# A change to a kernel

A Trainium2 kernel in Tile for eight cores. Each change is traced through the code before it is run; then its result is given, and at the end why.

## The inputs

From the reference program:

~~~python
D_MODEL = 1024
BATCH = 1
SEQ = 1024
DEPTH = 1
CHUNK = 64
CONV_WIDTH = 512
CONV_GROUPS = 8
CONV_TAPS = 3
N_HEADS = 8
HEAD_DIM = 64
ATTN_WIDTH = N_HEADS * HEAD_DIM
D_FF = 4 * D_MODEL
Q_BLOCK = 128
N_MOD = 6
EPS = 1e-6
IN_COLS = 3 * CONV_WIDTH + 3 * ATTN_WIDTH + 2 * D_MODEL
kernel_name = "hybrid_shortconv_stickbreaking_block"
_drawn_inputs = setup_float32
def setup_float32(seed: int = 0) -> dict:
    key = jax.random.key(0)
    ks = jax.random.split(key, 16)
    f32 = jnp.float32
    L, D = DEPTH, D_MODEL
    def nrm(k, shape, fan_in):
        return jax.random.normal(k, shape, f32) * (fan_in ** -0.5)
    def gain(k):
        return 1.0 + 0.05 * jax.random.normal(k, (L, D), f32)
    return {
        "x": jax.random.normal(ks[0], (BATCH, SEQ, D), f32),
        "c": jax.random.normal(ks[1], (BATCH, D), f32),
        "w_ada": nrm(ks[2], (L, D, N_MOD * D), D) * 0.5,
        "b_ada": 0.01 * jax.random.normal(ks[3], (L, N_MOD * D), f32),
        "g_pre_mix": gain(ks[4]),
        "g_post_mix": gain(ks[5]),
        "g_pre_mlp": gain(ks[6]),
        "g_post_mlp": gain(ks[7]),
        "w_in": nrm(ks[8], (L, D, IN_COLS), D),
        "conv_w": nrm(ks[9], (L, CONV_TAPS, CONV_WIDTH), CONV_TAPS),
        "w_proj_conv": nrm(ks[10], (L, CONV_WIDTH, D), CONV_WIDTH),
        "w_proj_attn": nrm(ks[11], (L, ATTN_WIDTH, D), ATTN_WIDTH),
        "w_out": nrm(ks[12], (L, D, D), D),
        "w_mlp_in": nrm(ks[13], (L, D, D_FF), D),
        "w_mlp_out": nrm(ks[14], (L, D_FF, D), D_FF),
    }
def setup_float32(seed=0):
    import zlib
    import numpy as np
    out = dict(_drawn_inputs(seed))
    spreads = {}
    factors = {'b_ada': 3.55, 'g_post_mlp': 2.777}
    for name, (base, spread) in spreads.items():
        noise = np.random.default_rng([zlib.crc32(name.encode()), seed]).standard_normal(out[name].shape)
        drawn = base * np.exp(spread * noise) if base else spread * noise
        out[name] = __import__('jax').numpy.asarray(drawn.astype(out[name].dtype))
    for name, factor in factors.items():
        out[name] = (out[name] * factor).astype(out[name].dtype)
    return out
def setup_inputs():
    return {k: jnp.asarray(v).astype(jnp.bfloat16) for k, v in setup_float32(0).items()}
~~~

## The kernel

This version passes the check below. Lines that stand in the diff are not repeated here, as marked.

~~~python
from contextlib import ExitStack
import numpy as np
from concourse import mybir, bass
import concourse.tile as tile
from concourse.libnrt import PhysicalAddress, get_dma_mask_from_physical, logical_to_physical_core_id
ACT = mybir.ActivationFunctionType
ALU = mybir.AluOpType
AX = mybir.AxisListType
BF = mybir.dt.bfloat16
F32 = mybir.dt.float32
ET = mybir.EngineType
G8 = [list(range(8))]
SH = ("core_a", "core_b", "hbm")
EPS = 1e-6
NEG = 30000.0
def input_shard_spec():
    return {
        "x": (None, SH, None),
        "w_ada": (None, SH, None),
        "c": (None, SH),
        "conv_w": (None, None, SH),
    }
def _consts():
    j = np.arange(128)[:, None]
    m = np.arange(128)[None, :]
    ident = (j == m).astype(np.float32)
    ntri = -(j >= m).astype(np.float32)
    nones = -np.ones((128, 128), np.float32)
    mask = np.where(j >= m, -NEG, 0.0).astype(np.float32)
    return np.concatenate([ident, ntri, nones, mask], axis=1).astype(mybir.dt.np(BF))
def _parity():
    r = np.arange(8)[:, None] % 2
    return np.repeat(r, 128, axis=1).astype(np.float32).astype(mybir.dt.np(BF))
def kernel(tc, ins, outs):
    nc = tc.nc
    x_in = ins["x"][0]
    out = outs[0][0]
    pid = nc.partition_id()
    es = ExitStack()
    with es:
        sb = es.enter_context(tc.sbuf_pool(name="sb", bufs=1))
        ps = es.enter_context(tc.psum_pool(name="ps", bufs=1))
        es1 = ExitStack()
# ... lines 44 to 54 stand in the diff
        nc.sync.dma_start(out=xr[:], in_=x_in)
        cT = small("cT", 1, BF)
        nc.scalar.dma_start(out=cT[:], in_=ins["c"][:, :].rearrange("b p -> p b"))
        wada = s1.tile([128, 6144], BF, name="wada")
        wa_in = ins["w_ada"][0]
        nc.scalar.dma_start(out=wada[:, 0:2048], in_=wa_in[:, 0:2048])
        cst = sb.tile([128, 512], BF, name="cst")
        ctab = nc.inline_tensor(_consts(), name="consts_tab")
        ptab = nc.inline_tensor(_parity(), name="parity_tab")
        nc.sync.dma_start(out=cst[:], in_=ctab[:])
        ident = cst[:, 0:128]
        ntri = cst[:, 128:256]
        nones = cst[:, 256:384]
        maskb = cst[:, 384:512]
        prm = s1.tile([128, 128], BF, name="prm")
        nc.vector.memset(prm[:], 0.0)
        prm2 = s1.tile([128, 128], BF, name="prm2")
# ... lines 72 to 79 stand in the diff
        wcol(4)
# ... lines 81 to 87 stand in the diff
            tc.add_manual_dep(d.ins, inst.ins.name, mybir.DependencyInfo(mybir.DependencyClass.Sync, mybir.DependencyReason.DATA), reason=why)
        def bulk(dst, src):
            d = nc.sync.dma_start(out=dst, in_=src)
            while gates:
                after(d, gates.pop(), "gate")
            if len(chain) >= 2:
                after(d, chain[-2], "throttle")
            chain.append(d)
        mhalf = small("mhalf")
        nc.gpsimd.memset(mhalf[:], -0.5)
        def rsqrt(r, m):
            e = sb.tile([128, 1], F32, name="rse", tag="rse", bufs=4)
            nc.gpsimd.tensor_scalar(e[:], m[:], EPS, None, ALU.add)
            nc.gpsimd.tensor_tensor(r[:], e[:], mhalf[:], ALU.pow)
        mgA = sb.tile([128, 8, 16], F32, name="mgA")
        mgB = sb.tile([128, 8, 32], F32, name="mgB")
        hTa = s1.tile([128, 8, 4, 128], BF, name="hTa")
        hTb = s1.tile([128, 8, 4, 128], BF, name="hTb")
        tG = sb.tile([128, 8, 2, 128], BF, name="tG")
        Ec = sb.tile([128, 8, 128], BF, name="Ec")
        Ea = sb.tile([128, 8, 128], BF, name="Ea")
        junk = s1.tile([128, 1024], BF, name="junk")
        ssx = small("ssx")
        nc.scalar.activation(junk[:], xr[:], ACT.Square, scale=1.0 / 32.0, accum_out=ssx[:])
        rsx = small("rsx")
        rsqrt(rsx, ssx)
# ... lines 114 to 120 stand in the diff
        for j in range(16):
            nc.tensor.matmul(mpA[:, j:j + 1], lhsT=wada[:, j * 128:(j + 1) * 128], rhs=cT[:], start=True, stop=True)
        xp = tp_tile("xp")
        xT = s1.tile([128, 8, 128], BF, name="xT")
        for k in range(8):
            nc.tensor.transpose(xp[:, k, :], xh[:, k * 128:(k + 1) * 128], ident)
        nc.vector.tensor_copy(xT[:, 0:4, :], xp[:, 0:4, :])
        nc.scalar.copy(xT[:, 4:8, :], xp[:, 4:8, :])
        msA = small("msA", 16)
        nc.vector.tensor_copy(msA[:], mpA[:, 0:16])
        prmT_ps = mm_tile("prmT_ps")
        nc.tensor.matmul(prmT_ps[:, 0:128], lhsT=prm[:], rhs=ident, start=True, stop=True)
        prmT = small("prmT", 128)
        nc.vector.tensor_copy(prmT[:], prmT_ps[:, 0:128])
        cs = ExitStack()
        cc = cs.enter_context(tc.collective(replica_groups=G8, shared_outs=[mgA[:], hTa[:], hTb[:], mgB[:], tG[:], Ec[:], Ea[:]], sems=7))
        sA, sXa, sXb, sB, sC, sAt, sG = cc.sems
        iA = cc.remote_dma_broadcast_einops(mgA[:], msA[:], remote_sem=sA, repeat="R p f -> S p R f")
        iXa = cc.remote_dma_broadcast_einops(hTa[:].rearrange("p r k t -> p r (k t)"), xT[:, 0:4, :].rearrange("p k t -> p (k t)"), remote_sem=sXa, repeat="R p f -> S p R f")
        iXb = cc.remote_dma_broadcast_einops(hTb[:].rearrange("p r k t -> p r (k t)"), xT[:, 4:8, :].rearrange("p k t -> p (k t)"), remote_sem=sXb, repeat="R p f -> S p R f")
        hold()
        cc.wait_inc(sA, iA, acquire=[mgA[:]])
        keep_warm(12)
        def mod_sum(mg, lo, n, nm):
            md = small("md" + nm, n)
            nc.vector.tensor_reduce(md[:], mg[:].rearrange("p r j -> p j r"), axis=AX.X, op=ALU.add)
            nc.vector.tensor_tensor(md[:], md[:], prmT[:, lo:lo + n], ALU.add)
            return md
        md1 = mod_sum(mgA, 0, 16, "a")
        gs1 = small("gs1", 8)
        nc.vector.scalar_tensor_tensor(gs1[:], md1[:, 8:16], 1.0, prmT[:, 48:56], ALU.add, ALU.mult)
        sh1 = small("sh1", 8, BF)
        nc.vector.tensor_copy(sh1[:], md1[:, 0:8])
        cc.wait_inc(sXa, iXa, acquire=[hTa[:]])
        cc.wait_inc(sXb, iXb, acquire=[hTb[:]])
        wt = s1.tile([128, 8, 640], BF, name="wt")
        def wscale(k, lo, hi, act=False):
            if act:
                nc.scalar.activation(wt[:, k, lo:hi], wraw[:, k, lo:hi], ACT.Copy, scale=gs1[:, k:k + 1])
            else:
# ... lines 161 to 166 stand in the diff
        nc.sync.dma_start(out=prm2[0:8, :], in_=ins["g_pre_mlp"][0].rearrange("(j p) -> j p", p=128))
        nc.sync.dma_start(out=prm2[8:16, :], in_=ins["g_post_mix"][0].rearrange("(j p) -> j p", p=128))
        nc.sync.dma_start(out=prm2[16:24, :], in_=ins["g_post_mlp"][0].rearrange("(j p) -> j p", p=128))
        for i in range(2):
            nc.sync.dma_start(out=prm2[32:35, 64 * i:64 * i + 64], in_=ins["conv_w"][0])
        nc.sync.dma_start(out=prm2[36:37, :], in_=ptab[bass.ds(pid, 1), :])
        bulk(wada[:, 2048:4096], wa_in[:, 2048:4096])
        bulk(wada[:, 4096:6144], wa_in[:, 4096:6144])
        wpc = sb.tile([128, 4, 1024], BF, name="wpc")
        wpa = sb.tile([128, 4, 1024], BF, name="wpa")
        wo = sb.tile([128, 8, 1024], BF, name="wo")
        for dst, nm in ((wpc, "w_proj_conv"), (wpa, "w_proj_attn")):
            for h in range(2):
                bulk(dst[:, 2 * h:2 * h + 2, :], ins[nm][0][256 * h:256 * (h + 1), :].rearrange("(s p) n -> p s n", p=128))
        for h in range(4):
            bulk(wo[:, 2 * h:2 * h + 2, :], ins["w_out"][0][256 * h:256 * (h + 1), :].rearrange("(k p) n -> p k n", p=128))
        w1 = ins["w_mlp_in"][0]
        w2 = ins["w_mlp_out"][0]
        NG = 8
        wis, wos = [], []
        def load_group(g, pool, bufs):
            a = pool.tile([128, 8, 512], BF, name="wi", tag="w8", bufs=bufs)
            b = pool.tile([128, 4, 1024], BF, name="wmo", tag="w8", bufs=bufs)
            for h in range(2):
                bulk(a[:, 4 * h:4 * h + 4, :], w1[512 * h:512 * (h + 1), g * 512:(g + 1) * 512].rearrange("(k p) n -> p k n", p=128))
            for h in range(2):
                bulk(b[:, 2 * h:2 * h + 2, :], w2[g * 512 + 256 * h:g * 512 + 256 * (h + 1), :].rearrange("(k p) n -> p k n", p=128))
            wis.append(a)
            wos.append(b)
        load_group(0, sb, 4)
        load_group(1, sb, 4)
        pb = mm_tile("pb")
        bias = small("bias", 5)
        bq = small("bq")
        bg = small("bg", 2)
        def biasmm(gs):
            for g in gs:
                for k in range(8):
                    nc.tensor.matmul(pb[:, g:g + 1], lhsT=wraw[:, k, g * 128:(g + 1) * 128], rhs=sh1[:, k:k + 1], start=(k == 0), stop=(k == 7))
            nc.vector.tensor_copy(bias[:, gs[0]:gs[-1] + 1], pb[:, gs[0]:gs[-1] + 1])
        def hx(k, c):
            t = hTa if k < 4 else hTb
            return t[:, 4 * c:4 * c + 4, k % 4, :]
        def proj(p, g, c, ks):
            for k in ks:
                nc.tensor.matmul(p[:], lhsT=wt[:, k, g * 128:(g + 1) * 128], rhs=hx(k, c), start=(k == 0), stop=(k == 7))
        qT = s1.tile([64, 1024], BF, name="qT")
        kT = s1.tile([64, 1024], BF, name="kT")
        vT = s1.tile([128, 1024], BF, name="vT")
        vN = s1.tile([128, 8, 128], BF, name="vN")
        bS = s1.tile([128, 512], BF, name="bS")
        uS = s1.tile([128, 1024], BF, name="uS")
# ... lines 219 to 243 stand in the diff
        m_even = small("m_even")
# ... lines 245 to 321 stand in the diff
            for lo, gcol, sc in ((0, 8, 0.5), (24, 16, 1.0)):
                v = small("v%d" % gcol, 8)
                nc.vector.scalar_tensor_tensor(v[:], md2[:, lo:lo + 8], sc, prmT2[:, gcol:gcol + 8], ALU.mult, ALU.mult)
                D = s1.tile([128, 8, 128], BF, name="D", tag="D", bufs=2)
                for j in range(8):
# ... lines 327 to 333 stand in the diff
                p = mm_tile("pv")
# ... lines 335 to 386 stand in the diff
        Ea2 = sb.tile([128, 4, 128], BF, name="Ea2")
        for e2, e in ((Ec2, Ec), (Ea2, Ea)):
            ev = e[:].rearrange("p (s two) f -> p s two f", two=2)
            nc.vector.tensor_tensor(e2[:], ev[:, :, 0, :], ev[:, :, 1, :], ALU.add)
        r1 = bvec(Ds[0], "1")
        r2 = bvec(Ds[1], "2")
        sh2 = mods[0][:, 8:16]
        es1.close()
        s2 = es.enter_context(tc.sbuf_pool(name="s2", bufs=1, reuse_waits="tile"))
# ... lines 396 to 402 stand in the diff
            return p
        m1 = s2.tile([128, 2, 512], BF, name="m1")
        m2 = s2.tile([128, 2, 512], BF, name="m2")
        mT = s2.tile([128, 8, 128], BF, name="mT")
        pyc = [ymm(Ec2, wpc, h) for h in range(2)]
        pya = [ymm(Ea2, wpa, h) for h in range(2)]
        def r3(ap):
            return ap.rearrange("p (k t) -> p k t", k=4)
        def gate(h, i):
            return tG[:, 4 * i + 2 * h:4 * i + 2 * h + 2, :, :].rearrange("p r j t -> p (r j) t")
        for h in range(2):
            nc.vector.scalar_tensor_tensor(r3(m1[:, h, :]), gate(h, 0), 1.0, r3(pyc[h][:]), ALU.add, ALU.mult)
        for h in range(2):
# ... lines 416 to 422 stand in the diff
                    nc.tensor.matmul(pm[h][:], lhsT=mT[:, k, :], rhs=wo[:, k, H[h]], start=(k == 0), stop=(k == 7))
        um = s2.tile([128, 1024], F32, name="um", tag="um")
        x1 = s2.tile([128, 1024], F32, name="x1")
        jk2 = s2.tile([128, 512], BF, name="jk2")
# ... lines 427 to 470 stand in the diff
            rl = s2.tile([128, 512], BF, name="rl", tag="rl", bufs=2)
            nc.scalar.activation(rl[:], p[:], ACT.Relu)
            f = s2.tile([128, 512], BF, name="ff", tag="ff", bufs=2)
            nc.vector.tensor_tensor(f[:], rl[:], rl[:], ALU.mult)
            ffs.append(f)
        def mlp_out(g):
            for j in range(4):
                for h in range(2):
                    nc.tensor.matmul(pf[h][:], lhsT=ffs[g][:, j * 128:(j + 1) * 128], rhs=wos[g][:, j, H[h]], start=(g == 0 and j == 0), stop=(g == NG - 1 and j == 3))
        mlp_in(0)
        for g in range(1, NG):
            if g == 2:
                load_group(7, sb, 4)
            mlp_in(g)
            mlp_out(g - 1)
        mlp_out(NG - 1)
        uf = s2.tile([128, 1024], F32, name="uf", tag="um")
        res = s2.tile([128, 1024], BF, name="res")
        for h in range(2):
            nc.vector.tensor_tensor(uf[:, H[h]], pf[h][:], r2[:, H[h]], ALU.mult)
        sqf = small("sqf", 2)
        for h in range(2):
            nc.scalar.activation(jk[:], pf[h][:], ACT.Square, scale=1.0 / 32.0, accum_out=sqf[:, h:h + 1])
        fin = [sb.tile([128, 8, 512], BF, name="fin", tag="w8", bufs=4) for _ in range(2)]
        cf = es.enter_context(tc.collective(replica_groups=G8, shared_outs=[fin[0][:], fin[1][:]], sems=2))
        rf = small("rf")
        sf = small("sf")
        nc.gpsimd.tensor_scalar(sf[:], sqf[:, 0:1], sqf[:, 1:2], EPS, ALU.add, ALU.add)
        nc.gpsimd.tensor_tensor(rf[:], sf[:], mhalf[:], ALU.pow)
        outr = out.rearrange("(r p) f -> p r f", p=128)
        for h in range(2):
            nc.vector.scalar_tensor_tensor(res[:, H[h]], uf[:, H[h]], rf[:], x1[:, H[h]], ALU.mult, ALU.add)
            nc.sync.dma_start(out=outr[:, 0, H[h]], in_=res[:, H[h]])
        for arm in tc.SwitchCoreId([ET.Pool, ET.SP], n=256):
            me = arm.logical % 8
            base = arm.logical - me
            root = logical_to_physical_core_id(base, arm.pa.node_id, trn_type="TRN2")
            tgt = PhysicalAddress.from_phys(root)
            mask = get_dma_mask_from_physical(arm.pa.phys, tgt.phys)
            if me == 0:
                cf.wait_entry_barrier(synchronizes=[fin[0][:], fin[1][:]])
                inc = sum(bin(get_dma_mask_from_physical(logical_to_physical_core_id(base + r, arm.pa.node_id, trn_type="TRN2"), tgt.phys)).count("1") for r in range(1, 8))
                for h in range(2):
                    cf.wait_inc(cf.sems[h], inc, acquire=[fin[h][:]])
                    nc.sync.dma_start(out=outr[:, 1:8, H[h]], in_=fin[h][:, 1:8, :])
            else:
                for h in range(2):
                    cf.remote_dma(fin[h][:, me, :], res[:, H[h]], remote_sem=cf.sems[h], pid=tgt.pnc, routing_id=tgt.rid, dma_engine_mask=mask)
~~~

## The check

Each version is built for the chip and then run in the instruction-level simulator with its race detector on. The run must end, and the outputs must be finite and agree with the reference within bounds. A version can fail by a data race, a semaphore race, a deadlock, NaN or inf, wrong values, a read of memory that it has not written, or a refusal by the build. The simulator fills memory that was never written with NaN and refuses most reads of bytes that still belong to an earlier tile. Tile gives a tile its slot at its first write; tiles of one tag take their slots in the order in which the code first writes them, while other ready work may be reordered; a deadlock over slots is found when the kernel is built.

## Change 1, to the kernel above

~~~diff
--- before.py
+++ after.py
@@ -44,11 +44,13 @@
         s1 = es1.enter_context(tc.sbuf_pool(name="s1", bufs=1))
         es.enter_context(tc.manual_schedule(engines={ET.PE, ET.Activation, ET.DVE, ET.Pool, ET.SP}))
         def mm_tile(name):
-            return ps.tile([128, 512], F32, name=name, tag="mm", bufs=5)
+            return ps.tile([128, 512], F32, name=name, tag="mm", bufs=2)
+        def zz_tile(name):
+            return ps.tile([128, 512], F32, name=name, tag="zz", bufs=4)
         def tp_tile(name):
             return ps.tile([128, 8, 128], BF, name=name, tag="tp", bufs=1)
         def acc_tile(name):
-            return ps.tile([128, 512], F32, name=name, tag="acc", bufs=2)
+            return ps.tile([128, 512], F32, name=name, tag="acc", bufs=1)
         def small(name, n=1, dt=F32):
             return sb.tile([128, n], dt, name=name)
         xr = sb.tile([128, 1024], BF, name="xr")
@@ -72,8 +74,11 @@
         nc.vector.memset(prm2[:], 0.0)
         w_in = ins["w_in"][0]
         wraw = s1.tile([128, 8, 640], BF, name="wraw")
+        gates = []
         def wcol(s):
-            nc.sync.dma_start(out=wraw[:, :, 64 * s:64 * s + 64], in_=w_in[:, bass.ds(pid * 64 + 512 * s, 64)].rearrange("(k p) n -> p k n", p=128))
+            d = nc.sync.dma_start(out=wraw[:, :, 64 * s:64 * s + 64], in_=w_in[:, bass.ds(pid * 64 + 512 * s, 64)].rearrange("(k p) n -> p k n", p=128))
+            while gates:
+                after(d, gates.pop(), "gate")
         wcol(3)
         nc.sync.dma_start(out=prm[0:48, :], in_=ins["b_ada"][0].rearrange("(j p) -> j p", p=128))
         nc.sync.dma_start(out=prm[48:56, :], in_=ins["g_pre_mix"][0].rearrange("(j p) -> j p", p=128))
@@ -81,7 +86,6 @@
         wcol(2)
         wcol(5)
         chain = []
-        gates = []
         def hold():
             gates.append(nc.gpsimd.nop())
         def after(d, inst, why):
@@ -114,7 +118,7 @@
         xh = s1.tile([128, 1024], BF, name="xh")
         nc.vector.tensor_scalar(xh[:], xr[:], rsx[:], None, ALU.mult)
         def keep_warm(n, w=512):
-            warm = mm_tile("warm")
+            warm = acc_tile("warm")
             for _ in range(n):
                 nc.tensor.matmul(warm[:, 0:w], lhsT=ident, rhs=cst[:, 0:w], start=True, stop=True)
         mpA = mm_tile("mpA")
@@ -161,6 +165,8 @@
                 nc.vector.tensor_scalar(wt[:, k, lo:hi], wraw[:, k, lo:hi], gs1[:, k:k + 1], None, ALU.mult)
         for k in range(8):
             wscale(k, 128, 384, act=(k % 4 == 2))
+        dsp = small("dsp")
+        nc.scalar.activation(dsp[:], mhalf[:], ACT.Softplus)
         wcol(0)
         wcol(1)
         nc.sync.dma_start(out=wraw[:, :, 384:640], in_=w_in[:, bass.ds(pid * 256 + 3072, 256)].rearrange("(k p) n -> p k n", p=128))
@@ -219,25 +225,30 @@
         vc = s1.tile([128, 514], BF, name="vc")
         nc.vector.memset(vc[0:64, 0:2], 0.0)
         H = [slice(0, 512), slice(512, 1024)]
-        p1 = [mm_tile("p1"), None]
-        p2 = [mm_tile("p2"), None]
+        p1 = [None, None]
+        p2 = [None, None]
         for c in range(2):
-            if c:
-                p1[1], p2[1] = acc_tile("p1"), acc_tile("p2")
+            p1[c], p2[c] = zz_tile("p1"), zz_tile("p2")
             proj(p1[c], 1, c, range(0, 4))
             proj(p2[c], 2, c, range(0, 4))
         biasmm([1, 2])
         nc.vector.tensor_scalar(bq[:], bias[:, 1:2], 0.125, None, ALU.mult)
+        def u_evac(c):
+            nc.vector.tensor_scalar(uS[64:128, H[c]], p1[c][0:64, :], bias[0:64, 1:2], None, ALU.add)
+        def v_evac(c):
+            nc.vector.tensor_scalar(vT[64:128, H[c]], p2[c][64:128, :], bias[64:128, 2:3], None, ALU.add)
         for c in range(2):
             proj(p1[c], 1, c, range(4, 8))
             nc.scalar.activation(qT[:, H[c]], p1[c][64:128, :], ACT.Identity, bias=bq[64:128, :], scale=0.125)
             proj(p2[c], 2, c, range(4, 8))
             nc.vector.tensor_scalar(kT[:, H[c]], p2[c][0:64, :], bias[0:64, 2:3], None, ALU.add)
+            if c == 0:
+                u_evac(0)
+                v_evac(0)
+        u_evac(1)
+        v_evac(1)
         prmT2_ps = tp_tile("prmT2_ps")
         nc.tensor.transpose(prmT2_ps[:, 0, :], prm2[:], ident)
-        for c in range(2):
-            nc.vector.tensor_scalar(vT[64:128, H[c]], p2[c][64:128, :], bias[64:128, 2:3], None, ALU.add)
-            nc.vector.tensor_scalar(uS[64:128, H[c]], p1[c][0:64, :], bias[0:64, 1:2], None, ALU.add)
         prmT2 = small("prmT2", 128)
         nc.vector.tensor_copy(prmT2[:], prmT2_ps[:, 0, :])
         m_odd = prmT2[:, 36:37]
@@ -245,77 +256,74 @@
         nc.vector.tensor_scalar(m_even[:], m_odd, -1.0, 1.0, ALU.mult, ALU.add)
         for k in range(8):
             wscale(k, 0, 128)
-        biasmm([0])
-        sp = {}
-        def qlo(i, c):
-            return max(0, 128 * (i - 4 * c))
-        def zmm(p, i, c, first_only):
-            lo = qlo(i, c)
-            diag = i >= 4 * c
-            nc.tensor.matmul(p[:, lo:512], lhsT=kT[:, i * 128:(i + 1) * 128], rhs=qT[:, c * 512 + lo:(c + 1) * 512], start=True, stop=first_only and not diag)
-            if diag:
-                nc.tensor.matmul(p[:, lo:lo + 128], lhsT=ident, rhs=maskb, start=False, stop=first_only)
-        Ss = {}
-        def softplus(i, c):
-            p = mm_tile("pz")
-            zmm(p, i, c, True)
-            lo = qlo(i, c)
-            s = s1.tile([128, 512], BF, name="sp", tag="sp", bufs=12)
-            nc.scalar.activation(s[:, lo:512], p[:, lo:512], ACT.Softplus)
-            sp[i, c] = s
-        def running(i, c):
-            last = 4 * c + 3
-            if i == last - 1:
-                Ss[i, c] = sp[last, c]
-            elif i < last - 1:
-                S = s1.tile([128, 512], BF, name="S", tag="S", bufs=10)
-                lo, lo2 = qlo(i + 1, c), qlo(i + 2, c)
-                if lo2 > lo:
-                    nc.vector.tensor_copy(S[:, lo:lo2], sp[i + 1, c][:, lo:lo2])
-                nc.vector.tensor_tensor(S[:, lo2:512], Ss[i + 1, c][:, lo2:512], sp[i + 1, c][:, lo2:512], ALU.add)
-                Ss[i, c] = S
-        for i in (3, 2, 1, 0):
-            softplus(i, 0)
-            running(i, 0)
-        vp = tp_tile("vp")
-        for t in range(8):
-            nc.tensor.transpose(vp[:, t, 0:64], vT[64:128, t * 128:(t + 1) * 128], ident[64:128, 64:128])
-        nc.vector.tensor_scalar(vN[:, :, 0:64], vp[:, :, 0:64], m_even[:], None, ALU.mult)
-        nc.vector.tensor_scalar(vN[:, :, 64:128], vp[:, :, 0:64], m_odd, None, ALU.mult)
-        p0 = [None, None]
-        for c in range(2):
-            p0[c] = acc_tile("p0")
-            for n, i in enumerate((7, 6, 5, 4) if c == 0 else (3, 2, 1, 0)):
-                softplus(i, 1)
-                proj(p0[c], 0, c, range(2 * n, 2 * n + 2))
-                running(i, 1)
-            P = slice(64 * c, 64 * c + 64)
-            nc.vector.scalar_tensor_tensor(vc[P, 2:514], p0[c][64:128, :], bias[64:128, 0:1], uS[64:128, H[c]], ALU.add, ALU.mult)
-            nc.vector.tensor_scalar(bS[P, :], p0[c][0:64, :], bias[0:64, 0:1], None, ALU.add)
-        mpB = mm_tile("mpB")
-        for j in range(32):
-            nc.tensor.matmul(mpB[:, j:j + 1], lhsT=wada[:, (16 + j) * 128:(17 + j) * 128], rhs=cT[:], start=True, stop=True)
-        msB = small("msB", 32)
-        nc.vector.tensor_copy(msB[:], mpB[:, 0:32])
-        iB = cc.remote_dma_broadcast_einops(mgB[:], msB[:], remote_sem=sB, repeat="R p f -> S p R f")
-        nc.vector.tensor_copy(vc[64:128, 0:2], vc[0:64, 512:514])
-        ya = s1.tile([128, 512], BF, name="ya")
-        yb = s1.tile([128, 512], BF, name="yb")
-        nc.vector.tensor_scalar(ya[:], vc[:, 2:514], prmT2[:, 34:35], None, ALU.mult)
-        nc.vector.scalar_tensor_tensor(yb[:], vc[:, 1:513], prmT2[:, 33:34], ya[:], ALU.mult, ALU.add)
-        nc.vector.scalar_tensor_tensor(ya[:], vc[:, 0:512], prmT2[:, 32:33], yb[:], ALU.mult, ALU.add)
-        nc.vector.tensor_tensor(yb[:], ya[:], bS[:], ALU.mult)
-        oC = s1.tile([128, 1024], BF, name="oC")
-        for c in range(2):
-            P = slice(64 * c, 64 * c + 64)
-            nc.vector.tensor_scalar(oC[0:64, H[c]], yb[P, :], m_even[P, :], None, ALU.mult)
-            nc.vector.tensor_scalar(oC[64:128, H[c]], yb[P, :], m_odd[P, :], None, ALU.mult)
-        iC = cc.remote_dma_broadcast_einops(Ec[:], oC[:].rearrange("p (s f) -> p s f", s=8), remote_sem=sC, rearrange="R p S f -> S p R f")
-        cc.wait_inc(sB, iB, acquire=[mgB[:]])
         ones = small("ones", 128, BF)
         nc.vector.memset(ones[:], 1.0)
+        oC = s1.tile([128, 1024], BF, name="oC")
+        tg = s1.tile([128, 8, 2, 128], BF, name="tg")
+        msB = small("msB", 32)
+        incs = {}
+        tanhs = []
+        def f_vp():
+            vp = tp_tile("vp")
+            for t in range(8):
+                nc.tensor.transpose(vp[:, t, 0:64], vT[64:128, t * 128:(t + 1) * 128], ident[64:128, 64:128])
+            nc.vector.tensor_scalar(vN[:, :, 0:64], vp[:, :, 0:64], m_even[:], None, ALU.mult)
+            nc.vector.tensor_scalar(vN[:, :, 64:128], vp[:, :, 0:64], m_odd, None, ALU.mult)
+        def f_modb():
+            mpB = mm_tile("mpB")
+            for j in range(32):
+                nc.tensor.matmul(mpB[:, j:j + 1], lhsT=wada[:, (16 + j) * 128:(17 + j) * 128], rhs=cT[:], start=True, stop=True)
+            nc.vector.tensor_copy(msB[:], mpB[:, 0:32])
+            incs["B"] = cc.remote_dma_broadcast_einops(mgB[:], msB[:], remote_sem=sB, repeat="R p f -> S p R f")
+            cc.wait_inc(sB, incs["B"], acquire=[mgB[:]])
+        p0 = [None, None]
+        def f_p0(c, n):
+            def run():
+                if n == 0:
+                    p0[c] = mm_tile("p0")
+                proj(p0[c], 0, c, range(2 * n, 2 * n + 2))
+                if n == 3:
+                    P = slice(64 * c, 64 * c + 64)
+                    nc.vector.scalar_tensor_tensor(vc[P, 2:514], p0[c][64:128, :], bias[64:128, 0:1], uS[64:128, H[c]], ALU.add, ALU.mult)
+                    nc.vector.tensor_scalar(bS[P, :], p0[c][0:64, :], bias[0:64, 0:1], None, ALU.add)
+                    if c == 1:
+                        conv_taps()
+            return run
+        def conv_taps():
+            nc.vector.tensor_copy(vc[64:128, 0:2], vc[0:64, 512:514])
+            ya = s1.tile([128, 512], BF, name="ya")
+            yb = s1.tile([128, 512], BF, name="yb")
+            nc.vector.tensor_scalar(ya[:], vc[:, 2:514], prmT2[:, 34:35], None, ALU.mult)
+            nc.vector.scalar_tensor_tensor(yb[:], vc[:, 1:513], prmT2[:, 33:34], ya[:], ALU.mult, ALU.add)
+            nc.vector.scalar_tensor_tensor(ya[:], vc[:, 0:512], prmT2[:, 32:33], yb[:], ALU.mult, ALU.add)
+            nc.vector.tensor_tensor(yb[:], ya[:], bS[:], ALU.mult)
+            for c in range(2):
+                P = slice(64 * c, 64 * c + 64)
+                nc.vector.tensor_scalar(oC[0:64, H[c]], yb[P, :], m_even[P, :], None, ALU.mult)
+                nc.vector.tensor_scalar(oC[64:128, H[c]], yb[P, :], m_odd[P, :], None, ALU.mult)
+            incs["C"] = cc.remote_dma_broadcast_einops(Ec[:], oC[:].rearrange("p (s f) -> p s f", s=8), remote_sem=sC, rearrange="R p S f -> S p R f")
+        def f_wg():
+            biasmm([3, 4])
+            nc.vector.tensor_scalar(bg[:], bias[:, 3:5], 0.5, None, ALU.mult)
+            for k in range(8):
+                wscale(k, 384, 640)
+        pgs = {}
+        def f_pg(c, i, n):
+            def run():
+                if n == 0:
+                    pgs[c, i] = mm_tile("pg")
+                proj(pgs[c, i], 3 + i, c, range(2 * n, 2 * n + 2))
+                if n == 3:
+                    tanhs.append((c, i))
+            return run
+        def flush_tanh():
+            while tanhs:
+                c, i = tanhs.pop(0)
+                nc.scalar.activation(tg[:, 4 * c:4 * c + 4, i, :], pgs[c, i][:].rearrange("p (s t) -> p s t", s=4), ACT.Tanh, bias=bg[:, i:i + 1], scale=0.5)
         Ds = []
+        mods = []
         gs2 = small("gs2", 8)
+        vcol2 = small("vcol2", 8)
         def modvecs():
             md2 = mod_sum(mgB, 16, 32, "b")
             nc.vector.scalar_tensor_tensor(gs2[:], md2[:, 16:24], 1.0, prmT2[:, 0:8], ALU.add, ALU.mult)
@@ -327,7 +335,6 @@
                     nc.vector.tensor_scalar(D[:, j, :], ident, v[:, j:j + 1], None, ALU.mult)
                 Ds.append(D)
             mods.append(md2)
-        mods = []
         def bvec(D, nm):
             r = sb.tile([128, 1024], F32, name="r" + nm)
             for h in range(2):
@@ -335,52 +342,94 @@
                 nc.tensor.matmul(p[:], lhsT=ones[:], rhs=D[:, 4 * h:4 * h + 4, :].rearrange("p a b -> p (a b)"), start=True, stop=True)
                 nc.vector.tensor_copy(r[:, H[h]], p[:])
             return r
-        for k in range(8):
-            wscale(k, 384, 640)
+        fillers = [f_vp, lambda: biasmm([0])] + [f_p0(c, n) for c in range(2) for n in range(4)]
+        fillers += [f_modb, f_wg]
+        fillers += [f_pg(c, i, n) for c in range(2) for i in range(2) for n in range(4)]
+        def fill(n):
+            for _ in range(n):
+                if fillers:
+                    fillers.pop(0)()
+        sp, Ss, zs, ats, po = {}, {}, {}, {}, {}
         oS = s1.tile([128, 1024], BF, name="oS")
-        po = {}
-        pend = []
-        def av(a, i, c):
+        zcol = small("zcol", 128, BF)
+        nc.vector.memset(zcol[:], 0.0)
+        def qlo(i, c):
+            return max(0, 128 * (i - 4 * c))
+        def zt(i, c):
+            p = zz_tile("pz")
             lo = qlo(i, c)
-            nc.tensor.matmul(po[c][:, lo:512], lhsT=vN[:, i, :], rhs=a[:, lo:512], start=(i == 0), stop=(i == 4 * c + 3))
-            if i == 4 * c + 3:
-                nc.vector.tensor_copy(oS[:, H[c]], po[c][:])
-        def block2(i, c):
+            diag = i >= 4 * c
+            nc.tensor.matmul(p[:, lo:512], lhsT=kT[:, i * 128:(i + 1) * 128], rhs=qT[:, c * 512 + lo:(c + 1) * 512], start=True, stop=not diag)
+            if diag:
+                nc.tensor.matmul(p[:, lo:lo + 128], lhsT=ident, rhs=maskb, start=False, stop=True)
+            s = s1.tile([128, 512], BF, name="sp", tag="sp", bufs=8)
+            nc.scalar.activation(s[:, lo:512], p[:, lo:512], ACT.Softplus)
+            zs[i, c], sp[i, c] = p, s
             last = 4 * c + 3
+            if i == last - 1:
+                Ss[i, c] = sp[last, c]
+            elif i < last - 1:
+                S = s1.tile([128, 512], BF, name="S", tag="S", bufs=6)
+                l1, l2 = qlo(i + 1, c), qlo(i + 2, c)
+                if l2 > l1:
+                    nc.vector.tensor_copy(S[:, l1:l2], sp[i + 1, c][:, l1:l2])
+                nc.vector.tensor_tensor(S[:, l2:512], Ss[i + 1, c][:, l2:512], sp[i + 1, c][:, l2:512], ALU.add)
+                Ss[i, c] = S
+        def tri(i, c):
+            p = zs[i, c]
             lo = qlo(i, c)
-            if i == 0:
-                po[c] = acc_tile("po")
-            p = mm_tile("pc")
-            zmm(p, i, c, False)
-            nc.tensor.matmul(p[:, lo:512], lhsT=ntri, rhs=sp[i, c][:, lo:512], start=False, stop=(i == last))
+            last = 4 * c + 3
+            nc.tensor.matmul(p[:, lo:512], lhsT=ntri, rhs=sp[i, c][:, lo:512], start=False, stop=(i == last), skip_group_check=True)
             if i < last:
                 l1 = qlo(i + 1, c)
-                nc.tensor.matmul(p[:, l1:512], lhsT=nones, rhs=Ss[i, c][:, l1:512], start=False, stop=True)
+                nc.tensor.matmul(p[:, l1:512], lhsT=nones, rhs=Ss[i, c][:, l1:512], start=False, stop=True, skip_group_check=True)
             a = s1.tile([128, 512], BF, name="aT", tag="aT", bufs=4)
             nc.scalar.activation(a[:, lo:512], p[:, lo:512], ACT.Exp)
-            pend.append((a, i, c))
-            if len(pend) > 2:
-                av(*pend.pop(0))
-        for c in range(2):
-            for i in range(4 * c + 4):
-                block2(i, c)
-                if c == 1 and i == 1:
-                    modvecs()
-        biasmm([3, 4])
-        nc.vector.tensor_scalar(bg[:], bias[:, 3:5], 0.5, None, ALU.mult)
-        for args in pend:
-            av(*args)
+            ats[i, c] = a
+        def av(i, c):
+            lo = qlo(i, c)
+            if i == 4 * c + 3:
+                po[c] = acc_tile("po")
+                nc.tensor.matmul(po[c][:], lhsT=zcol[:], rhs=cst[:], start=True, stop=False)
+            nc.tensor.matmul(po[c][:, lo:512], lhsT=vN[:, i, :], rhs=ats[i, c][:, lo:512], start=False, stop=(i == 0))
+            if i == 0:
+                nc.vector.tensor_copy(oS[:, H[c]], po[c][:])
+        P1 = [(i, 0) for i in (3, 2, 1, 0)]
+        P2 = [(i, 1) for i in (7, 6, 5, 4)]
+        P3 = [(i, 1) for i in (3, 2, 1, 0)]
+        for t in P1:
+            zt(*t)
+        fill(4)
+        for t in P1:
+            tri(*t)
+        fill(6)
+        for t, u in zip(P1, P2):
+            av(*t)
+            zt(*u)
+        fill(5)
+        for t in P2:
+            tri(*t)
+        flush_tanh()
+        fill(6)
+        for t, u in zip(P2, P3):
+            av(*t)
+            zt(*u)
+            fill(1)
+        modvecs()
+        fill(1)
+        for t in P3:
+            tri(*t)
+            fill(1)
+            flush_tanh()
+        for t in P3:
+            fill(1)
+            av(*t)
         iAt = cc.remote_dma_broadcast_einops(Ea[:], oS[:].rearrange("p (s f) -> p s f", s=8), remote_sem=sAt, rearrange="R p S f -> S p R f")
-        cc.wait_inc(sC, iC, acquire=[Ec[:]])
+        fill(100)
+        flush_tanh()
+        cc.wait_inc(sC, incs["C"], acquire=[Ec[:]])
         cc.wait_inc(sAt, iAt, acquire=[Ea[:]])
-        tg = s1.tile([128, 8, 2, 128], BF, name="tg")
-        for c in range(2):
-            for i in range(2):
-                p = mm_tile("pg")
-                proj(p, 3 + i, c, range(8))
-                nc.scalar.activation(tg[:, 4 * c:4 * c + 4, i, :], p[:].rearrange("p (s t) -> p s t", s=4), ACT.Tanh, bias=bg[:, i:i + 1], scale=0.5)
         iG = cc.remote_dma_broadcast_einops(tG[:].rearrange("p r i t -> p r (i t)"), tg[:].rearrange("p s i t -> p s (i t)"), remote_sem=sG, rearrange="R p S f -> S p R f")
-        hold()
         cc.wait_inc(sG, iG, acquire=[tG[:]])
         cs.close()
         Ec2 = sb.tile([128, 4, 128], BF, name="Ec2")
@@ -396,7 +445,7 @@
         for g in range(2, 7):
             load_group(g, s2, 10)
         def ymm(E, w, h):
-            p = mm_tile("py")
+            p = zz_tile("py")
             for m in range(4):
                 for s in range(4):
                     nc.tensor.matmul(p[:, m * 128:(m + 1) * 128], lhsT=w[:, s, (4 * h + m) * 128:(4 * h + m + 1) * 128], rhs=E[:, s, :], start=(s == 0), stop=(s == 3))
@@ -416,7 +465,7 @@
             nc.vector.scalar_tensor_tensor(r3(m2[:, h, :]), gate(h, 1), 1.0, r3(pya[h][:]), ALU.add, ALU.mult)
             nc.vector.tensor_tensor(mT[:, 4 * h:4 * h + 4, :], r3(m1[:, h, :]), r3(m2[:, h, :]), ALU.add)
         jk = s2.tile([128, 512], BF, name="jk")
-        pm = [acc_tile("pm") for _ in range(2)]
+        pm = [mm_tile("pm") for _ in range(2)]
         for kh in range(2):
             for h in range(2):
                 for k in range(4 * kh, 4 * kh + 4):
@@ -427,44 +476,52 @@
         sqA = small("sqA", 2)
         sqB = small("sqB", 2)
         sqC = small("sqC", 2)
-        for h in range(2):
+        ssxe = small("ssxe")
+        nc.vector.tensor_scalar(ssxe[:], ssx[:], EPS, None, ALU.add)
+        sA_, rm, rx, tC, tB = (small(n) for n in ("sA_", "rm", "rx", "tC", "tB"))
+        def sqa(h):
             nc.scalar.activation(jk[:], pm[h][:], ACT.Square, scale=0.5 / 32.0, accum_out=sqA[:, h:h + 1])
+        def sqc(h):
+            nc.scalar.activation(jk[:], um[:, H[h]], ACT.Square, scale=1.0 / 32.0, accum_out=sqC[:, h:h + 1])
+        def umf(h):
             nc.vector.tensor_tensor(um[:, H[h]], pm[h][:], r1[:, H[h]], ALU.mult)
-            nc.scalar.activation(jk[:], um[:, H[h]], ACT.Square, scale=1.0 / 32.0, accum_out=sqC[:, h:h + 1])
+        def sqb(h):
             nc.vector.scalar_tensor_tensor(jk2[:], um[:, H[h]], 2.0 / 1024.0, xr[:, H[h]], ALU.mult, ALU.mult, accum_out=sqB[:, h:h + 1])
-        rm = small("rm")
-        sA_ = small("sA_")
+        sqa(0)
+        umf(0)
+        sqb(0)
+        sqa(1)
+        umf(1)
+        sqc(0)
+        sqc(1)
+        sqb(1)
         nc.gpsimd.tensor_scalar(sA_[:], sqA[:, 0:1], sqA[:, 1:2], EPS, ALU.add, ALU.add)
         nc.gpsimd.tensor_tensor(rm[:], sA_[:], mhalf[:], ALU.pow)
-        tB = small("tB")
-        tC = small("tC")
-        nc.gpsimd.tensor_tensor(tB[:], sqB[:, 0:1], sqB[:, 1:2], ALU.add)
-        nc.gpsimd.tensor_scalar(tC[:], sqC[:, 0:1], sqC[:, 1:2], rm[:], ALU.add, ALU.mult)
-        nc.gpsimd.tensor_tensor(tC[:], tC[:], tB[:], ALU.add)
-        nc.gpsimd.tensor_scalar(tC[:], tC[:], rm[:], ssx[:], ALU.mult, ALU.add)
-        nc.gpsimd.tensor_scalar(tC[:], tC[:], 0.0, EPS, ALU.max, ALU.add)
-        rx = small("rx")
+        nc.vector.tensor_tensor(tB[:], sqB[:, 0:1], sqB[:, 1:2], ALU.add)
+        nc.vector.tensor_scalar(tC[:], sqC[:, 0:1], sqC[:, 1:2], rm[:], ALU.add, ALU.mult)
+        nc.vector.tensor_scalar(tC[:], tC[:], tB[:], rm[:], ALU.add, ALU.mult)
+        nc.vector.tensor_scalar(tC[:], tC[:], ssxe[:], EPS, ALU.add, ALU.max)
         nc.gpsimd.tensor_tensor(rx[:], tC[:], mhalf[:], ALU.pow)
-        keep_warm(26)
+        keep_warm(13)
+        xh2 = s2.tile([128, 1024], BF, name="xh2")
+        hp = [tp_tile("hp"), ps.tile([128, 8, 128], BF, name="hp2", tag="zz", bufs=4)]
+        h2T = s2.tile([128, 8, 128], BF, name="h2T")
         for h in range(2):
             nc.vector.scalar_tensor_tensor(x1[:, H[h]], um[:, H[h]], rm[:], xr[:, H[h]], ALU.mult, ALU.add)
-        xh2 = s2.tile([128, 1024], BF, name="xh2")
-        hp = [tp_tile("hp"), ps.tile([128, 8, 128], BF, name="hp2", tag="mm", bufs=5)]
-        h2T = s2.tile([128, 8, 128], BF, name="h2T")
-        for h in range(2):
-            nc.vector.tensor_scalar(xh2[:, H[h]], x1[:, H[h]], rx[:], None, ALU.mult)
+        nc.scalar.activation(xh2[:, H[0]], x1[:, H[0]], ACT.Copy, scale=rx[:])
+        nc.vector.tensor_scalar(xh2[:, H[1]], x1[:, H[1]], rx[:], None, ALU.mult)
         for h in range(2):
             for k in range(4 * h, 4 * h + 4):
                 nc.tensor.transpose(hp[h][:, k, :], xh2[:, k * 128:(k + 1) * 128], ident)
             for k in range(4 * h, 4 * h + 4):
-                if k % 2 == 0:
+                if h == 1:
                     nc.vector.tensor_scalar(h2T[:, k, :], hp[h][:, k, :], gs2[:, k:k + 1], sh2[:, k:k + 1], ALU.mult, ALU.add)
                 else:
                     nc.scalar.activation(h2T[:, k, :], hp[h][:, k, :], ACT.Identity, bias=sh2[:, k:k + 1], scale=gs2[:, k:k + 1])
-        pf = [acc_tile("pf") for _ in range(2)]
+        pf = [mm_tile("pf") for _ in range(2)]
         ffs = []
         def mlp_in(g):
-            p = mm_tile("pff")
+            p = zz_tile("pff")
             for j in range(4):
                 for k in range(8):
                     nc.tensor.matmul(p[:, j * 128:(j + 1) * 128], lhsT=wis[g][:, k, j * 128:(j + 1) * 128], rhs=h2T[:, k, :], start=(k == 0), stop=(k == 7))
~~~

### Trace

1. Hunks in order.
   - PSUM tags: `mm` 5→2, new `zz` 4, `tp` 1, `acc` 2→1.
   - `gates` moves up and `wcol` consumes gates. `keep_warm` moves to `acc`. A dummy Softplus writes `dsp`.
   - `p1`/`p2` move to `zz`, with new `u_evac`/`v_evac`.
   - Attention is rewritten as `zt`/`tri`/`av` with a `fillers` list. `sp` goes 12→8, `S` 10→6, `aT` stays 4, `po` uses `acc`.
   - The mgB exchange, conv and gate projections become fillers, and the tanh moves to `flush_tanh`. The last `hold()` goes.
   - `py` and `pff` move to `zz`, `pm` and `pf` to `mm`, `hp2` to `zz`. The norm arithmetic is reordered.

2. PSUM space. Each tile is 512 fp32 or 8×128 bf16 per partition, which is 2 KiB, one bank. 2 + 4 + 1 + 1 = 8 banks, the whole of PSUM as the Trainium skill gives it under "PSUM — Partial Sum Buffer". It fits exactly, so the slot counts per tag become the question.

3. `wcol` calls `after`, which is defined further down. For `wcol(3)`, `wcol(4)`, `wcol(2)` and `wcol(5)` no `hold()` has run and `gates` is empty, so the call is not reached. `wcol(0)` comes after `hold()` and after `def after`. Closed. `dsp` reads `mhalf`, already written by `nc.gpsimd.memset(mhalf[:], -0.5)`.

4. `zz`, early part. `p1[0], p2[0], p1[1], p2[1]` take four slots. Both c=0 tiles are read by the qT, kT, u and v evacuations, and so are the c=1 tiles, all before the first `zt`. P1 then takes four. `tri` for P1 ends each with Exp before P2's `zt` is written, and the same holds for P3. Closed.

5. Accumulation in a `zz` bank. The z matmul with `start=True` clears the bank's bits and sets those of `lo:512`. `tri` later writes `lo:512` and `l1:512` with `start=False`, both inside the set columns, so they add. No other group starts in that bank meanwhile, because each `zz` tile owns its bank. The Softplus read between is an access to the same tile, so the later matmul is ordered after it. The mask was already added in `zt` and stays in the sum. Closed.

6. `po`: does descending i lose columns? For c=1 the order is 7..0 with lo = 384, 256, 128, 0, 0... The matmul `lhsT=zcol, rhs=cst, start=True` writes zeros to all 512 columns first, so each later `start=False` adds. `zcol` is memset before use. One `acc` slot serves warm, `po[0]` and `po[1]`; `po[0]` is read into `oS` in the last P1 `av`, before `po[1]` is written. Closed.

7. `sp`, `S` and `aT`. Twelve `sp` tiles run through 8 slots: P3's four follow P1's `tri`, after which P1's tiles have no reader. `S` has 2 + 6 = 8 tiles through 6 slots; the seventh needs a c=0 tile whose `tri` is past. `aT` has four per `tri` loop, and each group is consumed by `av` before the next `tri` loop. Closed.

8. `mm` with two slots. `mpA` and `prmT_ps` are evacuated early. `pb` is first written by `biasmm([1, 2])` and held until `biasmm([3, 4])` in `f_wg`. One slot remains for `p0[0]`, then `p0[1]`, then `mpB`. Each is read out inside its own last filler, before the next is written. Closed up to `f_wg`.

9. The gate tiles. The filler indices are:
   - 0 `f_vp`, 1 `biasmm([0])`, 2–9 `f_p0`, 10 `f_modb`, 11 `f_wg`;
   - 12–15 pg(0,0), 16–19 pg(0,1), 20–23 pg(1,0), 24–27 pg(1,1).

   The calls consume them so:
   - `fill(4)` runs 0–3, `fill(6)` 4–9, `fill(5)` 10–14.
   - After the P2 `tri` loop, `flush_tanh()` runs, but pg(0,0) has had only n = 0, 1, 2, so `tanhs` is empty and nothing is emitted.
   - The next `fill(6)` runs 15–20: pg(0,0) ends, pg(0,1) is written whole, and index 20 is pg(1,0) with n = 0, whose `mm_tile("pg")` is the third `pg` tile.

10. Is a slot free at index 20? `pb` is released after `f_wg`, and `p0` and `mpB` are finished, so both slots belong to pg(0,0) and pg(0,1). Their only reader is the Tanh in `flush_tanh`. The next call to it is inside `for t in P3:` after `tri(*t)` and `fill(1)`. So the first matmul of pg(1,0) waits for a Tanh that the code writes later.

11. Can that Tanh be reached? The PE's code order after the waiting matmul is `av(7,1)`, `zt(3,1)`, further `av` and `zt`, then `tri(3,1)`. The Activation order before the Tanh is Softplus of (3,1), (2,1), (1,1), (0,1), then Exp of (3,1). Softplus (3,1) reads `pz`, which the PE writes behind the blocked matmul. The cycle is: pg(1,0) matmul ← slot ← Tanh(0,0) ← Softplus(3,1) on the Activation queue ← z matmul(3,1) on the PE queue ← pg(1,0) matmul.

12. Could reordering break it? `av`, `zt` and `tri` for P3 need no `mm` slot, so a scheduler free to lift them past the blocked matmul would escape. But `tc.manual_schedule(engines={ET.PE, ET.Activation, ET.DVE, ET.Pool, ET.SP})` names both engines of the cycle, and the hand-interleaved fillers only make sense if code order stands. The Trainium skill states that ScalarE is strict FIFO and that MATMULs start and complete in program order, so the queues do not escape either.

13. The shortage also widens: pg(1,1) n=0, index 24, is written by the fourth `fill(1)` of the P2/P3 loop, again before any Tanh. Four gate tiles are asked for where two slots exist. The old code emitted each Tanh right after its projection.

14. Exchanges. `incs["C"]` is set at filler 9 and `incs["B"]` at 10, before the wait on C and before `modvecs`, which reads `mgB` after its `wait_inc`. Closed.

15. The tail. Four `py` tiles use the four `zz` slots, and the `m1`/`m2` reads free them for `hp2` and `pff`. `pm` takes both `mm` slots and `um`/`sqA` read them before `pf`. The norm is ssx + EPS + rm·(B + rm·C), the earlier sum regrouped. All scalars are fp32 columns in SBUF. `rx` as an activation scale is a `[128,1]` pointer, which is legal. Closed.

16. Weighing: data values, PSUM accumulation and exchanges close. The remaining fault is the slot cycle of steps 9–11, independent of timing if code order is kept and found when the kernel is built. The one doubt is how far the scheduler may move PE work. The forecast is a deadlock over the `mm` slots.

Verdict before the run: it deadlocks (chance of passing: 13 in 100).

### Result

The version deadlocked.

~~~text
concourse.bass_interp.DeadlockException: Deadlock detected!
Tile pg_580 (needed by I-581, InstMatmult from kernel.py::218) is waiting for a slot of tag 'mm' of pool 'ps' (bufs=2); all of that tag's slots are held by pg_547, pg_571.
If the tiles on a line above must be live at the same time, raise bufs= for their tag or give some of them another tag.
Core 0, ins I-582, InstMatmult from kernel.py::218 deadlocked waiting for instruction I-581, InstMatmult from kernel.py::218 to start in instruction I-582
Core 0, ins I-584, InstMatmult from kernel.py::393 deadlocked waiting for instruction I-582, InstMatmult from kernel.py::218 to start in instruction I-584
Core 0, ins I-585, InstMatmult from kernel.py::394 deadlocked waiting for instruction I-584, InstMatmult from kernel.py::393 to start in instruction I-585
Core 0, ins I-587, InstMatmult from kernel.py::362 deadlocked waiting for instruction I-585, InstMatmult from kernel.py::394 to start in instruction I-587
Core 0, ins I-589, InstActivation from kernel.py::366 deadlocked waiting for instruction I-587, InstMatmult from kernel.py::362 to complete in instruction I-589
Core 0, ins I-593, InstMatmult from kernel.py::218 deadlocked waiting for instruction I-582, InstMatmult from kernel.py::218 to start in instruction I-593
Core 0, ins I-593, InstMatmult from kernel.py::218 deadlocked waiting for instruction I-587, InstMatmult from kernel.py::362 to start in instruction I-593
Core 0, ins I-595, InstMatmult from kernel.py::394 deadlocked waiting for instruction I-584, InstMatmult from kernel.py::393 to start in instruction I-595
Core 0, ins I-595, InstMatmult from kernel.py::394 deadlocked waiting for instruction I-594, InstMatmult from kernels/tile
~~~

## Trying a fix

Steps 9 to 11 found this fault: the message's pg_580 is pg(1,0) at filler 20, and its holders pg_547 and pg_571 are pg(0,0) and pg(0,1) in the two mm slots. Their Tanh reads must be emitted before that third tile's first write.

~~~diff
--- before.py
+++ after.py
@@ -312,4 +312,6 @@
             def run():
                 if n == 0:
+                    if len(tanhs) == 2:
+                        flush_tanh()
                     pgs[c, i] = mm_tile("pg")
                 proj(pgs[c, i], 3 + i, c, range(2 * n, 2 * n + 2))
~~~

At filler 20 both Tanh reads enter the Activation queue behind P2's Exp and ahead of P3's Softplus, so both slots free. Filler 24 finds one slot held by pg(1,0) and one free; the P3 loop flushes both remaining tiles before bvec takes mm tiles. PSUM stays at eight banks. The sp, S, aT and zz counts close as traced; the risk is a fault in the exchanges or the tail that the deadlock hid. Chance of passing: 80 in 100.

The patched version passed the check.

The pass confirms that releasing the gate tiles before the first matmul of filler 20 breaks the slot cycle; it was not run on a chip. The patch cures the fault and keeps the two `mm` slots. "Their Tanh reads must be emitted" asks too much of filler 20: one release, that of pg(0,0), suffices there. The patch gives up leaving both Tanhs to the `P3` loop's `flush_tanh()`. Another place is directly after each tile's n == 3 matmuls.

## Why change 1 failed

When all of its tag's slots are held, a tile cannot start until one of the holders is released, as the message shows. The releasing read must therefore not stand, on an in-order queue, behind work that itself waits for the blocked write. Here the Tanhs stood behind the Softplus of (3,1), whose z matmul was queued behind the blocked matmul of pg(1,0). In the passing kernel, `bufs=5` and a Tanh straight after each projection protected these tiles.

On a chip. The build stops while the instructions are being ordered, so no program exists and nothing reaches a chip.

The trace in hindsight. The forecast of a deadlock was right, and steps 9 to 11 decided it. Step 16 left open whether PE work might be lifted past the blocked matmul, and step 12 had argued against it partly on a guess about the hand-interleaving; the message's waits "to start" settle that it was not. Step 13's further request at index 24 was not reached in the failing run. The patched version does not have that shortage: by then the Tanhs of pg(0,0) and pg(0,1) no longer wait for a later flush, which leaves pg(1,0) and pg(1,1) for two slots.

To carry over. When a change cuts a tag's slots or defers the instruction that reads its tiles, number the interleaved work. At each new tile that finds all slots taken, check that a releasing read can run without waiting for that tile's first write, directly or through work ahead of it on an in-order queue.
